# A change to a kernel

A Trainium2 kernel in raw Bass. Each change is traced through the code before it is run; then its result is given, and at the end why.

## The inputs

From the reference program:

~~~python
D_MODEL = 1024
BATCH = 1
SEQ = 256
DEPTH = 2
BLOCK = 128
HEAD_DIM = 64
N_HEADS_FOX = 16
N_HEADS_DIL = 16
WIDTH_FOX = N_HEADS_FOX * HEAD_DIM
WIDTH_DIL = N_HEADS_DIL * HEAD_DIM
DIL_PATTERNS = ((128, 1), (512, 4), (2048, 16))
N_HEADS_RET = 4
RET_QK_DIM = 256
RET_V_DIM = 512
RET_CHUNK = 128
ROT_BASE = 10000.0
EPS = 1e-6
NEG = -1e30
N_EVEN = (DEPTH + 1) // 2
N_ODD = DEPTH // 2
EVEN_IN = 4 * WIDTH_FOX + N_HEADS_FOX + 4 * WIDTH_DIL
EVEN_MIX = WIDTH_FOX + WIDTH_DIL
ODD_IN = 2 * N_HEADS_RET * RET_QK_DIM + 2 * N_HEADS_RET * RET_V_DIM
ODD_MIX = N_HEADS_RET * RET_V_DIM
f32 = jnp.float32
DEPTH_2 = 1
MIX_WIDTH = D_MODEL
SSM_WIDTH = MIX_WIDTH // 2
SSM_GROUP = 16
SSM_GROUPS = SSM_WIDTH // SSM_GROUP
SSM_STATE = 64
ATTN_WIDTH = MIX_WIDTH - SSM_WIDTH
N_Q_HEADS = ATTN_WIDTH // HEAD_DIM
N_KV_HEADS = 2
Q_PER_KV = N_Q_HEADS // N_KV_HEADS
KV_WIDTH = N_KV_HEADS * HEAD_DIM
IN_WIDTH = SSM_WIDTH + ATTN_WIDTH + 2 * KV_WIDTH
WINDOW = 128
NORM_EPS = 1e-6
def setup_inputs(seed=0):
    out = dict(first_inputs(seed))
    for name, value in second_inputs(seed + 1).items():
        if name != "x":
            out[name + "_2"] = value
    return out
def setup_inputs(seed=0):
    import zlib
    import numpy as np
    out = dict(_drawn_inputs(seed))
    spreads = {}
    factors = {'even_norm': 4.076,
     'ssm_lambda_re_2': 200.0,
     'b_glu_2': 5.949,
     'attn_sinks_2': 4.355,
     'odd_norm': 8.0,
     'ssm_lambda_im_2': 34.712,
     'ssm_log_dt_2': 36.872,
     'ssm_b_re_2': 47.72,
     'ssm_b_im_2': 48.4,
     'ssm_c_re_2': 48.368,
     'ssm_c_im_2': 48.184}
    for name, (base, spread) in spreads.items():
        noise = np.random.default_rng([zlib.crc32(name.encode()), seed]).standard_normal(out[name].shape)
        drawn = base * np.exp(spread * noise) if base else spread * noise
        out[name] = __import__('jax').numpy.asarray(drawn.astype(out[name].dtype))
    for name, factor in factors.items():
        out[name] = (out[name] * factor).astype(out[name].dtype)
    return out
~~~

## The kernel

This version passes the check below. Parts that the changes do not touch are left out, as marked.

~~~python
from contextlib import ExitStack
import numpy as np
import concourse.bass as bass
from concourse import mybir
F32 = mybir.dt.float32
F32R = mybir.dt.float32r
I32 = mybir.dt.int32
ACT = mybir.ActivationFunctionType
ALU = mybir.AluOpType
P = 128
S = 256
NB = S // P
D = 1024
KD = D // P
# ... lines 15 to 17 left out
RET_H, RET_QK, RET_V = 4, 256, 512
SSM_W, SSM_G, SSM_N, SSM_C = 512, 32, 64, 16
ST = SSM_G * SSM_N // P
CT = SSM_W // P
# ... lines 22 to 27 left out
BANK = 512
# ... lines 29 to 45 left out
def constant_tables():
# ... lines 47 to 54 left out
    half = RET_QK // 2
# ... lines 56 to 99 left out
def build(nc, t):
    chunks, n_units = weight_chunks()
    number = {name: c[3] for name, c in chunks.items()}
    last_unit = {name: c[0] + c[1] - 1 for name, c in chunks.items()}
    with ExitStack() as ctx:
        sem = lambda name: ctx.enter_context(nc.semaphore(name))
        sb = lambda name, shape, dt=F32: ctx.enter_context(nc.sbuf_tensor(name, shape, dt))
# ... lines 107 to 110 left out
        act_t = sb("act_t", [P, 16, S], F32R)
# ... lines 112 to 120 left out
        mixed = sb("mixed", [P, NB, D])
# ... lines 122 to 131 left out
        row_a, row_b = sb("row_a", [P, D]), sb("row_b", [P, D])
        ident = sb("ident", [P, P])
# ... lines 134 to 137 left out
        N_ROWS = 5 * KD + 3 * CT + 2 * ST
        rows = sb("rows", [P, P])
        col = sb("col", [P, N_ROWS])
        COL_EVEN, COL_ODD, COL_MIX, COL_FFN = 0, KD, 2 * KD, 3 * KD
# ... lines 142 to 145 left out
        sumsq, sumsq_b, rstd = sb("sumsq", [P, 18]), sb("sumsq_b", [P, 18]), sb("rstd", [P, 18])
# ... lines 147 to 169 left out
        junk = over("junk", 10240, [P, NB, D])
# ... lines 171 to 175 left out
        c_in = [sb("c_in_re", [P, CT, SSM_N]), sb("c_in_im", [P, CT, SSM_N])]
# ... lines 177 to 181 left out
        u_p = over("u_p", 0, [P, CT, STEP, NC])
# ... lines 183 to 186 left out
        gelu_hi, gelu_lo = over("gelu_hi", 5632, [P, CT, S], F32R), over("gelu_lo", 6656, [P, CT, S], F32R)
        ssm_a, ssm_b = over("ssm_a", 8192, [P, CT, 2, 4, NC]), over("ssm_b", 10240, [P, CT, 2, 4, NC])
        y_ssm = [ssm_b[:, ct, 0].rearrange("p q n -> p (q n)") for ct in range(CT)]
        ssm_out, gate_z = over("ssm_out", 1024, [P, NB, 512]), over("gate_z", 2048, [P, NB, 512])
        rope_tmp = over("rope_tmp", 7168, [P, 768])
        ff_hi, ff_lo = over("ff_hi", 0, [P, KF, S], F32R), over("ff_lo", 5632, [P, KF, S], F32R)
        down_out, down_junk = (big[:, i * 2048:(i + 1) * 2048].rearrange("p (b n) -> p b n", b=NB) for i in range(2))
        ff_raw = big[:, 4096:6144].rearrange("p (i g n) -> p i g n", i=2, g=2)
        ff_val = big[:, 6144:7168].rearrange("p (i n) -> p i n", i=2)
        ps = ctx.enter_context(nc.psum_tensor("ps", [P, 8 * BANK], F32))
        def bank(b, width=BANK, at=0):
            return ps[:, b * BANK + at:b * BANK + at + width]
        landed = [sem(f"unit_landed_{i}") for i in range(RING)]
        hi_ready, lo_ready, lo_ready_pool, unit_used = sem("hi_ready"), sem("lo_ready"), sem("lo_ready_pool"), sem("unit_used")
        drained = [sem("chunk_drained_even"), sem("chunk_drained_odd")]
        x_in, ident_in, rows_in, late_in, masks_in, wf_in, b_in_landed, c_in_landed, tables_in, params_in = sem("x_in"), sem("ident_in"), sem("rows_in"), sem("late_in"), sem("masks_in"), sem("wf_in"), sem("b_in_landed"), sem("c_in_landed"), sem("tables_in"), sem("params_in")
        row_a_in, row_b_in, out_stored = sem("row_a_in"), sem("row_b_in"), sem("out_stored")
        fills = sem("fills")
        squared, rstd_ready, rstd_in_ready = sem("squared"), sem("rstd_ready"), sem("rstd_in_ready")
# ... lines 206 to 212 stand in the diff
        ang_ready, trig_ready = sem("ang_ready"), sem("trig_ready")
        b_wide_ready, b_turned, b_ready = sem("b_wide_ready"), sem("b_turned"), sem("b_ready")
        c_wide_ready, c_turned, c_ready = sem("c_wide_ready"), sem("c_turned"), sem("c_ready")
        wf_hi_ready, wf_lo_ready, f_done, f_abs, f_exp, f_ln = (sem(n) for n in ("wf_hi_ready", "wf_lo_ready", "f_done", "f_abs", "f_exp", "f_ln"))
        cum_ready, v_block_ready = sem("cum_ready"), sem("v_block_ready")
        cum_stored, cum_spread, forget_bias_ready = sem("cum_stored"), sem("cum_spread"), sem("forget_bias_ready")
        scores, scored, exped, prob_turned, pv_done = (sem(n) for n in ("scores", "scored", "exped", "prob_turned", "pv_done"))
        prob_copied, prob_copied_act = sem("prob_copied"), sem("prob_copied_act")
        inv_ready, gate_scaled, heads_out = sem("inv_ready"), sem("gate_scaled"), sem("heads_out")
        wave_ready, wave_sin = sem("wave_ready"), sem("wave_sin")
        ret_scores, ret_decayed, ret_pv, ret_var, ret_scale, ret_centered, ret_out = (sem(n) for n in ("ret_scores", "ret_decayed", "ret_pv", "ret_var", "ret_scale", "ret_centered", "ret_out"))
        drive_done, drive_read, v_ready, scan_done, state_ready, y_done = (sem(n) for n in ("drive_done", "drive_read", "v_ready", "scan_done", "state_ready", "y_done"))
        b_pow_ready, c_pow_ready, lag_done, lag_copied, lag_ready, fade_ready = (sem(n) for n in ("b_pow_ready", "c_pow_ready", "lag_done", "lag_copied", "lag_ready", "fade_ready"))
        gelu_hi_ready, gelu_ready, gelu_lo_ready = sem("gelu_hi_ready"), sem("gelu_ready"), sem("gelu_lo_ready")
        rope_ready, qk_turned, qk_ready = sem("rope_ready"), sem("qk_turned"), sem("qk_ready")
        ret_stats = sem("ret_stats")
        sink_sum, sink_exped, y_attn_ready = sem("sink_sum"), sem("sink_exped"), sem("y_attn_ready")
        sig_ready, ssm_out_ready = sem("sig_ready"), sem("ssm_out_ready")
        ff_raw_ready, silu_ready, ff_ready, ff_hi_ready, ff_lo_ready, ff_part = sem("ff_raw_ready"), sem("silu_ready"), sem("ff_ready"), sem("ff_hi_ready"), sem("ff_lo_ready"), sem("ff_part")
        def ffn_result(c, g):
            at = (4 * (c % 2) + 2 * g) * BANK
            return ps[:, at:at + 2 * BANK].rearrange("p (m v n) -> p m v n", m=2, v=2)
        def result(name, width=BANK):
            if name[0] == "down":
                at = (4 + 2 * name[1]) * BANK
                return ps[:, at:at + 2 * BANK].rearrange("p (b n) -> p b n", b=2)
            n = number[name]
            return ps[:, (n % 2) * 2 * BANK:(n % 2) * 2 * BANK + 2 * BANK].rearrange("p (b n) -> p b n", b=2)[:, :, 0:width]
        def chunk_done(eng, name):
            eng.wait_ge(unit_used, last_unit[name] + 1)
        def chunk_drained(eng, name):
            n = number[name]
            eng.wait_ge(drained[n % 2], n // 2 + 1)
        def drain_sem(name):
            return drained[number[name] % 2]
# ... lines 248 to 262 left out
        def squared_count(i):
            return sum(2 * NB if n in SPLIT else NB for n in range(i + 1))
# ... lines 265 to 299 left out
        def _(sp_eng):
# ... lines 301 to 315 left out
            for b in range(NB):
                for c in range(2):
                    half = slice(c * 512, (c + 1) * 512)
                    sp_eng.wait_ge(h_ready, NB + 2 * b + c + 1)
                    sp_eng.dma_start(t["out"][b * P:(b + 1) * P, half], x[:, b, half]).then_inc(out_stored, 16)
            sp_eng.wait_ge(out_stored, 16 * 2 * NB)
        @block.gpsimd
        def _(pool):
# ... lines 324 to 335 left out
            def root(i, width):
                c = slice(2 * i, 2 * i + 2)
                pool.wait_ge(squared, squared_count(i))
# ... lines 339 to 341 left out
                nc.gpsimd.tensor_tensor(rstd[:, c], rstd[:, c], neg_half[:, 0:2], ALU.pow).then_inc(rstd_ready, 1)
# ... lines 343 to 346 left out
            pool.wait_ge(unit_used, FORGET_AT)
            pool.dma_start(wf[:, 0:KD * FOX_H].rearrange("p (k h) -> p k h", k=KD), w_even[:, :, even_at["fa"]:even_at["fa"] + FOX_H]).then_inc(wf_in, 16)
            pool.wait_ge(unit_used, PARAMS_AT)
# ... lines 350 to 370 left out
            def split_lo(i):
                u = lower_by_pool[i]
                pool.wait_ge(hi_ready, u + 1)
                nc.gpsimd.tensor_tensor(w_lo[:, u % RING, :], stage[:, u % RING, :], w_hi[:, u % RING, :].bitcast(F32), ALU.subtract).then_inc(lo_ready_pool, 1)
# ... lines 375 to 392 left out
            def waves(i):
                w = slice(8 * i, 8 * i + 8)
                TS, TT = nc.gpsimd.tensor_scalar, nc.gpsimd.tensor_tensor
# ... lines 396 to 500 left out
        def _(act):
            next_unit = [0]
            def split_hi(until):
                for u in range(next_unit[0], min(until, n_units)):
                    act.wait_ge(landed[u % RING], 16 * (u // RING + 1))
                    if u >= RING:
                        act.wait_ge(unit_used, u - RING + 1)
                    nc.scalar.activation(w_hi[:, u % RING, :], stage[:, u % RING, :], ACT.Copy).then_inc(hi_ready, 1)
                next_unit[0] = max(next_unit[0], min(until, n_units))
            def ahead(name):
                split_hi(last_unit[name] + 1 + AHEAD)
# ... lines 512 to 516 left out
            def squares(i, src, junk, sums=sumsq):
                for b in range(NB):
                    nc.scalar.activation(junk(b), src(b), ACT.Square, accum_out=sums[:, 2 * i + b:2 * i + b + 1]).then_inc(squared, 1)
            def squares_half(i, c, src):
                half = slice(c * 512, (c + 1) * 512)
                squares(i, lambda b: src[:, b, half], lambda b: junk[:, b, half], (sumsq, sumsq_b)[c])
            def hi_of_turned(first, tiles, at, gain):
                for k in range(tiles):
                    act.wait_ge(turned, first + (k | 1) + 1)
                    nc.scalar.activation(act_t[:, at + k, :], ps[:, 4 * BANK + ((at + k) % 8) * S:4 * BANK + ((at + k) % 8 + 1) * S], ACT.Copy,
                                         scale=col[:, gain + k:gain + k + 1]).then_inc(act_hi, 1)
            def out_and_turn(kind, i, first, gain):
                ahead((kind, 0))
                split_hi(chunks[(kind, 1)][0] + 4)
                chunk_drained(act, (kind, 0))
# ... lines 532 to 535 left out
                chunk_drained(act, (kind, 1))
                squares_half(i, 1, x)
                hi_of_turned(first + 4, 4, 4, gain + 4)
            def hi_of_ret(h):
                for b in range(2):
                    act.wait_ge(turned, 2 * KD + 8 + 2 * h + b + 1)
                    nc.scalar.activation(ret_hi[:, b, h, :, :], bank(ODD_TURN_BANKS[2 * h + b]).rearrange("p (k n) -> p k n", k=2), ACT.Copy).then_inc(act_hi, 1)
            def hi_of_wide(parts):
                for i in parts:
                    act.wait_ge(turned, KD + i + 1)
                    nc.scalar.activation(act_t[:, 2 * i:2 * i + 2, :], bank(EVEN_TURN_BANKS[i]).rearrange("p (k n) -> p k n", k=2), ACT.Copy).then_inc(act_hi, 1)
            act.dma_start(ident[:], t["ident"]).then_inc(ident_in, 16)
# ... lines 548 to 566 left out
            nc.scalar.activation(sm["cos"][:], sm["abs"][:], ACT.Sin, bias=half_pi[:], scale=-1.0).then_inc(trig_ready, 1)
            for half, kind in enumerate(("ga", "gb")):
                for c in range(2):
# ... lines 570 to 574 left out
                    ins.then_inc(drain_sem((kind, c)), 1)
                    if (kind, c) == ("gb", 0):
                        act.wait_ge(wf_in, 16)
                        act.wait_ge(fills, 1)
                        nc.scalar.activation(wf_hi[:], wf[:], ACT.Copy).then_inc(wf_hi_ready, 1)
# ... lines 580 to 583 left out
            def exponentials(n):
# ... lines 585 to 587 left out
                nc.scalar.activation(e[:, 256:384], e[:, 256:384], ACT.Exp, bias=neg_max[:, 0, n:n + 1], scale=-1.0,
                                     accum_out=den[:, 0, n:n + 1]).then_inc(exped, 1)
            def copy_prob_act(n):
# ... lines 591 to 593 left out
                nc.scalar.activation(prob_t[:, n % 2, :], bank(2 + n % 2, 384), ACT.Copy).then_inc(prob_copied_act, 1)
            for half in range(2):
                v = "va" if half == 0 else "vb"
                if half == 1:
                    for part in range(2):
# ... lines 599 to 602 left out
                        for i in range(4):
                            nc.scalar.activation(b_turn[:, 2 * part + i // 2, i % 2], bank(4 + i).rearrange("p (t n) -> p t n", t=CT), ACT.Copy).then_inc(b_ready, 1)
                for c in range(2):
# ... lines 606 to 614 left out
                    ins.then_inc(drain_sem((v, c)), 1)
# ... lines 616 to 629 left out
            for q in range(4):
                r = slice(32 * q, 32 * q + 32)
                nc.scalar.activation(lag[r, :, :, r].rearrange("p s t n -> p t s n"), ps[r, 7 * BANK:8 * BANK].rearrange("p (t s n) -> p t s n", t=CT, s=STEP),
                                     ACT.Copy).then_inc(lag_copied, 1)
            for c in range(4):
# ... lines 635 to 638 left out
                ins.then_inc(drain_sem(("rv", c)), 1)
            for c in range(4):
# ... lines 641 to 644 left out
                ins.then_inc(drain_sem(("rg", c)), 1)
# ... lines 646 to 651 left out
            for b in range(NB):
                act.wait_ge(h_ready, b + 1)
                nc.scalar.activation(junk[:, b, :], x[:, b, :], ACT.Square, accum_out=sumsq[:, 6 + b:7 + b]).then_inc(squared, 1)
# ... lines 655 to 658 left out
            nc.scalar.activation(cos_t, cos_t, ACT.Sin, bias=half_pi[:], scale=-1.0).then_inc(wave_sin, 1)
# ... lines 660 to 663 left out
            for b in range(NB):
                ins = nc.scalar.activation(qkv[:, b, 0:SINK_H, :], result(("sq", 0))[:, b, :].rearrange("p (h d) -> p h d", d=HD), ACT.Copy,
                                           scale=rstd_in_q[:, b:b + 1])
            ins.then_inc(drain_sem(("sq", 0)), 1)
            chunk_done(act, ("skv", 0))
            for b in range(NB):
                heads = result(("skv", 0), 256)[:, b, :].rearrange("p (h d) -> p h d", d=HD)
                nc.scalar.activation(qkv[:, b, K_AT:V_AT, :].rearrange("p (k r) d -> p k r d", r=2), heads[:, 0:KV_H, :].unsqueeze(2).to_broadcast([P, KV_H, 2, HD]),
                                     ACT.Copy, scale=rstd_in[:, b:b + 1])
                ins = nc.scalar.activation(qkv[:, b, V_AT:V_AT + KV_H, :], heads[:, KV_H:2 * KV_H, :], ACT.Copy, scale=rstd_in[:, b:b + 1])
            ins.then_inc(drain_sem(("skv", 0)), 1)
            act.wait_ge(qk_turned, 1)
            nc.scalar.activation(q_t[:, 0:2, :].rearrange("p m n -> p (m n)"), bank(2), ACT.Copy)
            act.wait_ge(qk_turned, 2)
            nc.scalar.activation(k_t[:], bank(1).rearrange("p (k n) -> p k n", k=2), ACT.Copy).then_inc(qk_ready, 1)
            act.wait_ge(qk_turned, 3)
            nc.scalar.activation(q_t[:, 2:4, :].rearrange("p m n -> p (m n)"), bank(3), ACT.Copy).then_inc(qk_ready, 1)
            for n in range(32, 41):
                if n in (33, 35, 37):
                    split_hi(next_unit[0] + 1)
# ... lines 684 to 690 left out
            hi_of_turned(3 * KD + 16, 4, 0, COL_GATTN)
            squares(4, lambda b: y_attn[:, b, :], lambda b: q_t[:, 2 * b:2 * b + 2, :].rearrange("p k n -> p (k n)"))
            def take_attn_half(c):
                ahead(("mix_attn", c))
                chunk_done(act, ("mix_attn", c))
                act.wait_ge(rstd_ready, 5)
                for b in range(NB):
                    ins = nc.scalar.activation(mixed[:, b, c * 512:(c + 1) * 512], result(("mix_attn", c))[:, b, :], ACT.Copy, scale=rstd[:, 8 + b:9 + b])
                ins.then_inc(drain_sem(("mix_attn", c)), 1)
            for ct in range(CT):
                act.wait_ge(y_done, ct // 2 + 1)
                natural = lambda v: v.rearrange("p (n j) -> p n j", j=STEP)
                y = y_of(ct).rearrange("p j n -> p n j")
                nc.scalar.activation(natural(gelu_hi[:, ct, :]), y, ACT.Gelu_apprx_tanh).then_inc(gelu_hi_ready, 1)
                nc.scalar.activation(natural(y_ssm[ct]), y, ACT.Gelu_apprx_tanh).then_inc(gelu_ready, 1)
            take_attn_half(0)
            ahead(("glu", 1))
            chunk_drained(act, ("glu", 1))
            nc.scalar.activation(gate_z[:], gate_z[:], ACT.Sigmoid).then_inc(sig_ready, 1)
            ahead(("mix_attn", 1))
# ... lines 711 to 724 stand in the diff
                act.wait_ge(ff_ready, c + 1)
                nc.scalar.activation(ff_hi[:, 2 * c:2 * c + 2, :], ff_val[:, c % 2, :].rearrange("p (k n) -> p k n", k=2), ACT.Copy).then_inc(ff_hi_ready, 1)
            for c in range(11):
                ahead(("ffn", c))
                for g in range(2):
                    act.wait_ge(unit_used, last_unit[("ffn", c)] + g)
                    nc.scalar.activation(ff_raw[:, c % 2, g, :].rearrange("p (m n) -> p m n", m=2), ffn_result(c, g)[:, :, 1, :], ACT.Copy).then_inc(ff_part, 1)
                act.wait_ge(ff_raw_ready, c + 1)
                nc.scalar.activation(ff_raw[:, c % 2, 0, :], ff_raw[:, c % 2, 0, :], ACT.Silu).then_inc(silu_ready, 1)
                if c >= 1:
                    ff_hi_of(c - 1)
            ff_hi_of(10)
            ahead(("down", 0))
            chunk_done(act, ("down", 0))
            for b in range(NB):
                ins = nc.scalar.activation(down_out[:, b, 0:512], result(("down", 0))[:, b, :], ACT.Copy, scale=rstd[:, 14 + b:15 + b])
            ins.then_inc(down_copied, 1)
            act.wait_ge(down_copied, 1)
            squares_half_down = lambda c, b, src, scale=1.0: nc.scalar.activation(down_junk[:, b, c * 512:(c + 1) * 512], src, ACT.Square, scale=scale,
                                                                                  accum_out=(sumsq, sumsq_b)[c][:, 16 + b:17 + b])
            for b in range(NB):
                squares_half_down(0, b, down_out[:, b, 0:512]).then_inc(squared, 1)
            ahead(("down", 1))
            for b in range(NB):
                act.wait_ge(block_done, b + 1)
                squares_half_down(1, b, result(("down", 1))[:, b, :], rstd[:, 14 + b:15 + b]).then_inc(block_squared, 1)
        @block.vector
        def _(dve):
            next_unit = [0]
            def split_lo(until):
                for u in range(next_unit[0], min(until, n_units)):
                    if u in lower_by_pool:
                        continue
                    dve.wait_ge(hi_ready, u + 1)
                    nc.vector.tensor_tensor(w_lo[:, u % RING, :], stage[:, u % RING, :], w_hi[:, u % RING, :].bitcast(F32), ALU.subtract).then_inc(lo_ready, 1)
                next_unit[0] = max(next_unit[0], min(until, n_units))
            def ahead(name):
                split_lo(last_unit[name] + 1 + AHEAD)
# ... lines 763 to 767 left out
            TT, TS, STT = nc.vector.tensor_tensor, nc.vector.tensor_scalar, nc.vector.scalar_tensor_tensor
# ... lines 769 to 780 left out
            def lo_of_turned(n_hi, tiles, at, gain, lo_at):
                for k in range(tiles):
                    dve.wait_ge(act_hi, n_hi + (k | 1) + 1)
                    src = ps[:, 4 * BANK + ((at + k) % 8) * S:4 * BANK + ((at + k) % 8 + 1) * S]
                    STT(act_t[:, lo_at + k, :], src, col[:, gain + k:gain + k + 1], act_t[:, at + k, :].bitcast(F32), ALU.mult, ALU.subtract).then_inc(act_lo, 1)
            def lo_of_wide(parts):
                for i in parts:
                    dve.wait_ge(act_hi, KD + i + 1)
                    TT(y_lo[:, 2 * i:2 * i + 2, :], bank(EVEN_TURN_BANKS[i]).rearrange("p (k n) -> p k n", k=2), act_t[:, 2 * i:2 * i + 2, :].bitcast(F32),
                       ALU.subtract).then_inc(act_lo, 1)
            def lo_of_ret(h):
                for b in range(2):
                    dve.wait_ge(act_hi, 2 * KD + 8 + 2 * h + b + 1)
                    TT(y_lo[:, 4 * h + 2 * b:4 * h + 2 * b + 2, :], bank(ODD_TURN_BANKS[2 * h + b]).rearrange("p (k n) -> p k n", k=2),
                       ret_hi[:, b, h, :, :].bitcast(F32), ALU.subtract).then_inc(act_lo, 1)
# ... lines 796 to 801 left out
            TT(col[:, COL_MIX:COL_MIX + KD], col[:, COL_MIX:COL_MIX + KD], col[:, COL_FINAL:COL_FINAL + KD], ALU.mult).then_inc(col_ready, 1)
# ... lines 803 to 834 left out
            STT(sm["abs"][:], sm["r"][:], -1.0, sm["r"][:], ALU.mult, ALU.max).then_inc(ang_ready, 1)
# ... lines 836 to 864 left out
            TT(wf_lo[:], wf[:], wf_hi[:].bitcast(F32), ALU.subtract).then_inc(wf_lo_ready, 1)
# ... lines 866 to 882 left out
            STT(f_neg, f_in, -1.0, f_in, ALU.mult, ALU.min).then_inc(f_abs, 1)
# ... lines 884 to 887 left out
            def take_heads(name, dst, c):
# ... lines 889 to 894 left out
                ins.then_inc(drain_sem((name, c)), 1)
# ... lines 896 to 930 left out
            for half in range(2):
# ... lines 932 to 938 left out
                for i in range(16 + 4):
# ... lines 940 to 942 left out
                    if i == 1:
                        chunk_done(dve, v)
                        TS(v0[:, 1, 512:1024], result(v)[:, 1, :], rstd[:, 1:2], None, ALU.mult).then_inc(v_block_ready, 1)
# ... lines 946 to 953 left out
            def out_and_turn(kind, n_hi, gain):
                for c in range(2):
                    if c == 0:
                        ahead((kind, 0))
                    else:
                        split_lo(chunks[(kind, 1)][0] + 6 + AHEAD)
                        dve.wait_ge(unit_used, chunks[(kind, 1)][0] + 6)
# ... lines 961 to 964 left out
                    TT(dst, result((kind, c)), dst, ALU.add).then_inc(drain_sem((kind, c)), 1)
# ... lines 966 to 976 left out
            for kind, dst in (("rq", q1), ("rk", k1)):
                for c in range(2):
# ... lines 979 to 992 left out
                    ins.then_inc(drain_sem((kind, c)), 1)
                    dve.wait_ge(drain_sem((kind, c)), number[(kind, c)] // 2 + 1)
# ... lines 995 to 1013 left out
            def ret_gate(h):
                chunk_drained(dve, ("rg", h))
# ... lines 1016 to 1042 left out
            for b in range(NB):
                ins = STT(x[:, b, :], x[:, b, :], rstd[:, 4 + b:5 + b], row_a[:], ALU.mult, ALU.mult)
                ins.then_inc(h_ready, 1)
# ... lines 1046 to 1050 left out
            def ssm_drive(ct):
# ... lines 1052 to 1057 left out
                TT(a[:, 1], a[:, 1], b[:, 0], ALU.subtract).then_inc(v_ready, 1)
# ... lines 1059 to 1082 left out
            ins.then_inc(drain_sem(("u", 0)), 1)
# ... lines 1084 to 1094 left out
            chunk_drained(dve, ("sq", 0))
            chunk_drained(dve, ("skv", 0))
            rope()
            ssm_scan(1)
            for i in range(8 + 3):
# ... lines 1100 to 1103 left out
                if i >= 8:
                    split_lo(next_unit[0] + 1)
# ... lines 1106 to 1117 left out
            lo_of_turned(3 * KD + 16, 4, 0, COL_GATTN, KD)
            for ct in range(CT):
                dve.wait_ge(gelu_ready, ct + 1)
                TT(gelu_lo[:, ct, :], y_ssm[ct], gelu_hi[:, ct, :].bitcast(F32), ALU.subtract).then_inc(gelu_lo_ready, 1)
            ahead(("mix_attn", 0))
            dve.wait_ge(row_b_in, 16)
            for c, dst in ((1, gate_z), (0, ssm_out)):
                ahead(("glu", c))
                chunk_done(dve, ("glu", c))
                for b in range(NB):
                    ins = TT(dst[:, b, :], result(("glu", c))[:, b, :], row_b[:, c * 512:(c + 1) * 512], ALU.add)
                ins.then_inc(drain_sem(("glu", c)), 1)
            chunk_drained(dve, ("glu", 0))
            dve.wait_ge(sig_ready, 1)
            TT(ssm_out[:], ssm_out[:], gate_z[:], ALU.mult).then_inc(ssm_out_ready, 1)
            ahead(("mix_attn", 1))
            lo_of_turned(3 * KD + 20, 4, 4, COL_GSSM, KD + 4)
            dve.wait_ge(rstd_ready, 6)
            dve.wait_ge(row_a_in, 32)
# ... lines 1137 to 1178 stand in the diff
            def ff_lo_of(c):
                dve.wait_ge(ff_hi_ready, c + 1)
                TT(ff_lo[:, 2 * c:2 * c + 2, :], ff_val[:, c % 2, :].rearrange("p (k n) -> p k n", k=2), ff_hi[:, 2 * c:2 * c + 2, :].bitcast(F32),
                   ALU.subtract).then_inc(ff_lo_ready, 1)
            for c in range(11):
                ahead(("ffn", c))
                if c == 0:
                    take_row(3)
                gate, value = (ff_raw[:, c % 2, g, :].rearrange("p (m n) -> p m n", m=2) for g in range(2))
                dve.wait_ge(ff_part, 2 * c + 1)
                then(TT(gate, ffn_result(c, 0)[:, :, 0, :], gate, ALU.add))
                TT(gate, gate, rstd_row[:].unsqueeze(1).to_broadcast([P, 2, S]), ALU.mult).then_inc(ff_raw_ready, 1)
                dve.wait_ge(ff_part, 2 * c + 2)
                TT(value, ffn_result(c, 1)[:, :, 0, :], value, ALU.add).then_inc(drain_sem(("ffn", c)), 1)
                if c >= 1:
                    ff_lo_of(c - 1)
            ff_lo_of(10)
            for c in range(2):
                ahead(("down", c))
            dve.wait_ge(row_b_in, 32)
            for b in range(NB):
                dve.wait_ge(block_squared, b + 1)
                then(STT(down_out[:, b, 512:1024], result(("down", 1))[:, b, :], rstd[:, 14 + b:15 + b], row_b[:, 512:1024], ALU.mult, ALU.mult))
                dve.wait_ge(down_scaled, 1)
                dve.wait_ge(rstd_ready, 10 + b)
                for c in range(2):
                    half = slice(c * 512, (c + 1) * 512)
                    STT(x[:, b, half], down_out[:, b, half], rstd[:, 16 + b:17 + b], x[:, b, half], ALU.mult, ALU.add).then_inc(h_ready, 1)
        @block.tensor
        def _(pe):
            mm = nc.tensor.matmul
            def turn_rows(src, kts, at, first_kt=0):
                for k in range(kts):
                    for b in range(NB):
                        o = 4 * BANK + ((at + k) % 8) * S + b * P
                        ins = nc.tensor.transpose(ps[:, o:o + P], src(b, first_kt + k), ident[:])
                    ins.then_inc(turned, 1)
# ... lines 1216 to 1223 left out
            def turn_wide(parts):
                for i in parts:
                    pe.wait_ge(heads_out, i // 2 + 1)
                    if i == 4:
                        pe.wait_ge(act_lo, KD + 2)
# ... lines 1229 to 1233 left out
                    ins.then_inc(turned, 1)
            def turn_ret(h):
                pe.wait_ge(ret_out, h + 1)
                if h >= 2:
                    pe.wait_ge(act_lo, 2 * KD + 8 + 2 * (h - 1))
                for i in range(2 * h, 2 * h + 2):
# ... lines 1240 to 1244 left out
                    ins.then_inc(turned, 1)
            def start_chunk(name):
                n = number[name]
                if n >= 2:
                    pe.wait_ge(drained[n % 2], n // 2)
            def unit_of(name, j):
                u = chunks[name][0] + j
                pe.wait_ge(hi_ready, u + 1)
                per = chunks[name][2]
                view = lambda w: w[:, u % RING, :].rearrange("p (t n) -> p t n", t=per)
                return view(w_hi), view(w_lo)
            def lower_there(name, j):
                wait_lower(pe, chunks[name][0] + j)
            always = (lambda k: None, lambda k: None)
            def tokens_unit(name, j, a_hi, a_lo, k_tiles, there=always):
                per = chunks[name][2]
                hi, lo = unit_of(name, j)
                out = result(name, UNIT // per)
                tok = [slice(b * P, (b + 1) * P) for b in range(NB)]
# ... lines 1264 to 1276 left out
                ins.then_inc(unit_used, 1)
            def channels_unit(name, j, k_tiles, columns, there=always):
                hi, lo = unit_of(name, j)
# ... lines 1280 to 1293 left out
                ins.then_inc(unit_used, 1)
            def ffn_unit(name, j, there=always):
                hi, lo = unit_of(name, j)
# ... lines 1297 to 1308 left out
                ins.then_inc(unit_used, 1)
            x_hi = lambda k: act_t[:, k, :]
            x_lo = lambda k: act_t[:, KD + k, :]
# ... lines 1312 to 1320 left out
            def after_lo(count):
                return lambda k: pe.wait_ge(act_hi, count + k + 1), lambda k: pe.wait_ge(act_lo, count + k + 1)
            def keep_busy(n, at=7):
                for _ in range(n):
                    mm(bank(at, P), ones[:], ones[:], start=True, stop=True)
# ... lines 1326 to 1329 left out
            nc.tensor.transpose(ps[:, 0:N_ROWS], rows[0:N_ROWS, :], ident[0:N_ROWS, 0:N_ROWS]).then_inc(col_turned, 1)
# ... lines 1331 to 1364 left out
            def attend(first, heads, q_of, k_of, v_of, scores_made=0, between=lambda i, part: None, values_there=lambda: None):
                for i in range(scores_made - 2, heads + 1):
# ... lines 1367 to 1379 left out
                    if i >= 1:
# ... lines 1381 to 1390 left out
                        mm(bank(out, HD, col_at), e[:, 2 * P:3 * P], v_of(i - 1, 0), start=True, stop=True).then_inc(pv_done, 1)
                    between(i, 1)
            def values_and_attention(half):
# ... lines 1394 to 1398 left out
                for j in range(4):
                    if j == 3:
                        for name in ((v, 0), (("qa", "qb")[half], 1), (("ka", "kb")[half], 0), (("ka", "kb")[half], 1)):
                            chunk_drained(pe, name)
                        scores_of_pair(16 * half, (q_of(0), q_of(1)), (k_of(0), k_of(1)))
                    tokens_unit((v, 1), j, x_hi, x_lo, KD)
                def values_there():
                    chunk_drained(pe, (v, 1))
                    pe.wait_ge(v_block_ready, half + 1)
# ... lines 1408 to 1427 left out
            def wide_out(kind, lo_before, hi_of, late=lambda c, j: None):
                for c in range(2):
                    name = (kind, c)
                    start_chunk(name)
                    for j in range(8):
                        late(c, j)
                        if (c, j) == (1, 6):
                            chunk_drained(pe, (kind, 0))
                            turn_x(0)
                        tokens_unit(name, j, hi_of, lambda k: y_lo[:, k, :], 16, (lambda k: pe.wait_ge(act_hi, lo_before + k // 2 + 1), lambda k: pe.wait_ge(act_lo, lo_before + k // 2 + 1)))
# ... lines 1438 to 1442 left out
            for j in range(4):
                if j == 1:
                    chunk_drained(pe, ("even_out", 1))
# ... lines 1446 to 1475 left out
            def ret_values_of(h):
                chunk_drained(pe, ("rv", h))
# ... lines 1478 to 1484 left out
                mm(bank(hi_rows), e[:, 2 * P:3 * P], v1[:, 1, vv], start=False, stop=True).then_inc(ret_pv, 1)
            for step, name in enumerate(RET_STEPS):
                start_chunk(name)
                for j in range(chunks[name][1]):
                    tokens_unit(name, j, x_hi, x_lo, KD)
                    if 1 <= step <= RET_H and j == 0:
                        if step == 1:
                            for made in (("rq", 0), ("rq", 1), ("rk", 0), ("rk", 1)):
                                chunk_drained(pe, made)
# ... lines 1494 to 1503 left out
            for j in range(4):
                if j == 1:
                    chunk_drained(pe, ("odd_out", 1))
                    turn_x(4)
                channels_unit(("u", 0), j, KD, plain, after_lo(2 * KD + 16))
            def ssm_drives():
                chunk_drained(pe, ("u", 0))
# ... lines 1511 to 1517 left out
            def ssm_lags(ct):
                pe.wait_ge(drive_read, CT)
# ... lines 1520 to 1546 left out
            q_pair = lambda m, b: nc.tensor.transpose(ps[:, 2 * BANK + m * S + b * P:2 * BANK + m * S + (b + 1) * P], heads_of(b, 2 * m), ident[:])
# ... lines 1548 to 1551 left out
            for m in range(KV_H):
                for b in range(NB):
                    ins = nc.tensor.transpose(bank(1, P, m * S + b * P), heads_of(b, K_AT + 2 * m), ident[:])
# ... lines 1555 to 1567 left out
            rows_of = lambda i: slice((i % 2) * HD, (i % 2 + 1) * HD)
            attend(32, 8, lambda i: q_t[rows_of(i), i // 2, :], lambda i: k_t[rows_of(i), i // 4, :],
                   lambda i, b: qkv[:, b, V_AT + i // 4, :], 0, ssm_between)
            ssm_states(3)
            pe.wait_ge(y_attn_ready, 1)
            turn_rows(lambda b, k: y_attn[:, b, k * P:(k + 1) * P], 4, 0)
            def mix_part(kind, c, at, there=always):
                start_chunk((kind, c))
                for j in range(2):
                    tokens_unit((kind, c), j, lambda k: x_hi(at + k), lambda k: x_lo(at + k), CT, there)
            mix_part("mix_attn", 0, 0, after_lo(3 * KD + 16))
            for c in (1, 0):
                name = ("glu", c)
                start_chunk(name)
                for j in range(2):
                    tokens_unit(name, j, lambda k: gelu_hi[:, k, :], lambda k: gelu_lo[:, k, :], CT,
                                (lambda k: pe.wait_ge(gelu_hi_ready, k + 1), lambda k: pe.wait_ge(gelu_lo_ready, k + 1)))
# ... lines 1585 to 1619 stand in the diff
                    chunk_drained(pe, ("mix_ssm", 1))
                if c == 1:
                    pe.wait_ge(row_taken, 4)
                for j in range(4):
                    ffn_unit(("ffn", c), j, after_lo(3 * KD + 24) if c == 0 else always)
                    if (c, j) == (0, 2):
                        row_of_diag()
            for c in range(2):
                name = ("down", c)
                start_chunk(name)
                for j in range(KF // 2 - c * DOWN_LAST):
                    tokens_unit(name, j, lambda k: ff_hi[:, k, :], lambda k: ff_lo[:, k, :], KF, (lambda k: pe.wait_ge(ff_hi_ready, k // 2 + 1), lambda k: pe.wait_ge(ff_lo_ready, k // 2 + 1)))
            for b in range(NB):
                tok = slice(b * P, (b + 1) * P)
                for j in range(KF // 2 - DOWN_LAST, KF // 2):
                    hi, lo = unit_of(name, j)
                    lower_there(name, j)
                    for i in range(2):
                        k = 2 * j + i
                        passes = ((ff_hi[:, k, tok], hi[:, i, :]), (ff_hi[:, k, tok], lo[:, i, :]), (ff_lo[:, k, tok], hi[:, i, :]))
                        for n, (left, right) in enumerate(passes):
                            ins = mm(result(name)[:, b, :], left, right, start=False, stop=(k == KF - 1 and n == 2))
# ... lines 1642 to 1648 left out
_MATRIX = {
    "x": (S, D), "even_w_in": (D, 8208), "even_w_out": (2048, D), "odd_w_in": (D, 6144), "odd_w_out": (2048, D),
    "w_in_2": (D, 1280), "w_glu_2": (512, 1024), "w_out_2": (D, D), "w_gate_up_2": (D, 2 * DFF), "w_down_2": (DFF, D),
# ... lines 1652 to 1673 left out
~~~

## The check

Each version is built for the chip and then run in the instruction-level simulator with its race detector on. The run must end, and the outputs must be finite and agree with the reference within bounds. A version can fail by a data race, a semaphore race, a deadlock, NaN or inf, wrong values, a read of memory that it has not written, or a refusal by the build. The simulator fills memory that was never written with NaN and refuses most reads of bytes that still belong to an earlier tile.

## Change 1, to the kernel above

~~~diff
--- before.py
+++ after.py
@@ -206,7 +206,7 @@
         diag_ready, row_done, row_taken, mixed_ready = sem("diag_ready"), sem("row_done"), sem("row_taken"), sem("mixed_ready")
         down_scaled, down_copied, block_done, block_squared, mix_block, block_mean = sem("down_scaled"), sem("down_copied"), sem("block_done"), sem("block_squared"), sem("mix_block"), sem("block_mean")
         turned, act_hi, act_lo = sem("turned"), sem("act_hi"), sem("act_lo")
-        x_ready, h_ready, mix_gained = sem("x_ready"), sem("h_ready"), sem("mix_gained")
+        x_ready, x_turned, h_ready, mix_gained, first_hi, first_lo = (sem(n) for n in ("x_ready", "x_turned", "h_ready", "mix_gained", "first_hi", "first_lo"))
         dve_step, act_step, pool_step = sem("dve_step"), sem("act_step"), sem("pool_step")
         col_turned, col_ready = sem("col_turned"), sem("col_ready")
         ldt_ready, dt_ready, mdt_ready, mag_ready = sem("ldt_ready"), sem("dt_ready"), sem("mdt_ready"), sem("mag_ready")
@@ -711,14 +711,24 @@
             hi_of_turned(3 * KD + 20, 4, 4, COL_GSSM)
             squares(5, lambda b: ssm_out[:, b, :], lambda b: gate_z[:, b, :])
             take_attn_half(1)
-            ahead(("mix_ssm", 0))
-            for c in range(2):
-                for b in range(NB):
-                    act.wait_ge(mixed_ready, 2 * c + b + 1)
-                    half = slice(c * 512, (c + 1) * 512)
-                    nc.scalar.activation(junk[:, b, half], mixed[:, b, half], ACT.Square, scale=D**-0.5, accum_out=(sumsq, sumsq_b)[c][:, 12 + b:13 + b]).then_inc(squared, 1)
+            split_hi(last_unit[("mix_ssm", 1)] + 1)
+            def mix_squares(c, b):
+                act.wait_ge(mixed_ready, 2 * b + c + 1)
+                half = slice(c * 512, (c + 1) * 512)
+                nc.scalar.activation(junk[:, b, half], mixed[:, b, half], ACT.Square, scale=D**-0.5, accum_out=(sumsq, sumsq_b)[c][:, 12 + b:13 + b]).then_inc(squared, 1)
+            def hi_of_block(b, made):
+                for k in range(KD):
+                    act.wait_ge(x_turned, KD * b + (k | 1) + 1)
+                    o = 4 * BANK + k * S + b * P
+                    nc.scalar.activation(act_t[:, k, b * P:(b + 1) * P], ps[:, o:o + P], ACT.Copy, scale=col[:, COL_FFN + k:COL_FFN + k + 1]).then_inc(made, 1)
+            mix_squares(0, 0)
+            mix_squares(1, 0)
+            mix_squares(0, 1)
+            split_hi(last_unit[("mix_ssm", 1)] + 3)
+            hi_of_block(0, first_hi)
+            mix_squares(1, 1)
+            hi_of_block(1, act_hi)
             ahead(("mix_ssm", 1))
-            hi_of_turned(3 * KD + 24, KD, 0, COL_FFN)
             act.wait_ge(x_ready, 2 * NB)
             squares(7, lambda b: x[:, b, :], lambda b: junk[:, b, :])
             def ff_hi_of(c):
@@ -1137,42 +1147,48 @@
             halves = (slice(0, 512), slice(512, 1024))
             def mix_sum(c, b):
                 STT(mixed[:, b, halves[c]], result(("mix_ssm", c))[:, b, :], rstd[:, 10 + b:11 + b], mixed[:, b, halves[c]], ALU.mult, ALU.add).then_inc(mixed_ready, 1)
+            gained = (ssm_out, gate_z)
             def mix_gain(c, b):
-                dve.wait_ge(squared, squared_count(5) + 2 * c + b + 1)
-                return TT(mixed[:, b, halves[c]], mixed[:, b, halves[c]], row_a[:, halves[c]], ALU.mult)
+                dve.wait_ge(mixed_ready, 2 * b + c + 1)
+                TT(gained[c][:, b, :], mixed[:, b, halves[c]], row_a[:, halves[c]], ALU.mult).then_inc(drain_sem(("mix_ssm", c)) if b == 1 else mix_gained, 1)
             def mix_mean(b):
-                dve.wait_ge(squared, squared_count(5) + 2 + b + 1)
+                dve.wait_ge(squared, squared_count(5) + 2 * b + 2)
                 c = slice(12 + b, 13 + b)
                 STT(sumsq[:, c], sumsq[:, c], EPS, sumsq_b[:, c], ALU.add, ALU.add).then_inc(block_mean, 1)
             def x_add(c, b):
                 dve.wait_ge(rstd_ready, 7 + b)
-                STT(x[:, b, halves[c]], mixed[:, b, halves[c]], rstd[:, 12 + b:13 + b], x[:, b, halves[c]], ALU.mult, ALU.add).then_inc(x_ready, 1)
-            ahead(("mix_ssm", 0))
-            chunk_drained(dve, ("mix_attn", 0))
+                if b == 1:
+                    chunk_drained(dve, ("mix_ssm", c))
+                else:
+                    dve.wait_ge(mix_gained, c + 1)
+                STT(x[:, b, halves[c]], gained[c][:, b, :], rstd[:, 12 + b:13 + b], x[:, b, halves[c]], ALU.mult, ALU.add).then_inc(x_ready, 1)
+            def lo_of_block(b, hi_made, n_hi, made):
+                for k in range(KD):
+                    dve.wait_ge(hi_made, n_hi + (k | 1) + 1)
+                    o, tok = 4 * BANK + k * S + b * P, slice(b * P, (b + 1) * P)
+                    STT(act_t[:, KD + k, tok], ps[:, o:o + P], col[:, COL_FFN + k:COL_FFN + k + 1], act_t[:, k, tok].bitcast(F32), ALU.mult, ALU.subtract).then_inc(made, 1)
+            split_lo(last_unit[("mix_ssm", 1)] + 1)
+            for c in range(2):
+                chunk_drained(dve, ("mix_attn", c))
+                dve.wait_ge(mix_block, c + 1)
+                mix_sum(c, 0)
+                mix_gain(c, 0)
+            mix_mean(0)
             chunk_done(dve, ("mix_ssm", 0))
-            for b in range(NB):
-                mix_sum(0, b)
-            mix_gain(0, 0)
-            mix_gain(0, 1).then_inc(drain_sem(("mix_ssm", 0)), 1)
-            chunk_drained(dve, ("mix_attn", 1))
-            dve.wait_ge(mix_block, 1)
-            mix_sum(1, 0)
-            mix_gain(1, 0).then_inc(mix_gained, 1)
-            mix_mean(0)
+            mix_sum(0, 1)
+            mix_gain(0, 1)
+            x_add(0, 0)
+            x_add(1, 0)
+            split_lo(last_unit[("mix_ssm", 1)] + 2)
+            lo_of_block(0, first_hi, 0, first_lo)
             chunk_done(dve, ("mix_ssm", 1))
             mix_sum(1, 1)
-            chunk_drained(dve, ("mix_ssm", 0))
-            dve.wait_ge(mix_gained, 1)
-            x_add(0, 0)
+            mix_gain(1, 1)
             mix_mean(1)
-            x_add(1, 0)
-            mix_gain(1, 1).then_inc(drain_sem(("mix_ssm", 1)), 1)
-            chunk_drained(dve, ("mix_ssm", 1))
+            split_lo(last_unit[("mix_ssm", 1)] + 3)
             x_add(0, 1)
             x_add(1, 1)
-            lo_of_turned(3 * KD + 24, 4, 0, COL_FFN, KD)
-            split_lo(next_unit[0] + 1)
-            lo_of_turned(3 * KD + 28, 4, 4, COL_FFN + 4, KD + 4)
+            lo_of_block(1, act_hi, 3 * KD + 24, act_lo)
             split_lo(last_unit[("ffn", 0)] + 1)
             dve.wait_ge(rstd_ready, 9)
             spread(rstd[:, 14:16])
@@ -1585,35 +1601,41 @@
             mix_part("mix_attn", 1, 0)
             pe.wait_ge(ssm_out_ready, 1)
             turn_rows(lambda b, k: ssm_out[:, b, k * P:(k + 1) * P], 4, 4)
-            mix_part("mix_ssm", 0, 4, after_lo(3 * KD + 20))
-            name = ("mix_ssm", 1)
-            start_chunk(name)
-            for b in range(NB):
-                tok = slice(b * P, (b + 1) * P)
-                out = result(name)[:, b, :]
-                for j in range(2):
-                    hi, lo = unit_of(name, j)
-                    for i in range(2):
-                        k = 2 * j + i
-                        mm(out, x_hi(4 + k)[:, tok], hi[:, i, :], start=(k == 0), stop=False)
-                        mm(out, x_lo(4 + k)[:, tok], hi[:, i, :], start=False, stop=False)
-                    lower_there(name, j)
-                    for i in range(2):
-                        k = 2 * j + i
-                        ins = mm(out, x_hi(4 + k)[:, tok], lo[:, i, :], start=False, stop=(k == CT - 1))
-                    if b == 1:
-                        ins.then_inc(unit_used, 1)
-                if b == 0:
-                    ins.then_inc(mix_block, 1)
-            for b in range(NB):
-                keep_busy((6, 3)[b], (7, 0)[b])
+            def turn_block(b):
                 for k in range(KD):
                     if k % 4 == 0:
                         pe.wait_ge(x_ready, 2 * b + k // 4 + 1)
                     o = 4 * BANK + k * S + b * P
-                    ins = nc.tensor.transpose(ps[:, o:o + P], x[:, b, k * P:(k + 1) * P], ident[:])
-                    if b == 1:
-                        ins.then_inc(turned, 1)
+                    nc.tensor.transpose(ps[:, o:o + P], x[:, b, k * P:(k + 1) * P], ident[:]).then_inc(x_turned, 1)
+            for c in range(2):
+                start_chunk(("mix_ssm", c))
+            hi_there, lo_there = after_lo(3 * KD + 20)
+            for b in range(NB):
+                tok = slice(b * P, (b + 1) * P)
+                for c in range(2):
+                    name = ("mix_ssm", c)
+                    out = result(name)[:, b, :]
+                    for j in range(2):
+                        hi, lo = unit_of(name, j)
+                        for k in range(2 * j, 2 * j + 2):
+                            hi_there(k)
+                            mm(out, x_hi(4 + k)[:, tok], hi[:, k % 2, :], start=(k == 0), stop=False)
+                        for k in range(2 * j, 2 * j + 2):
+                            lo_there(k)
+                            mm(out, x_lo(4 + k)[:, tok], hi[:, k % 2, :], start=False, stop=False)
+                        lower_there(name, j)
+                        for k in range(2 * j, 2 * j + 2):
+                            ins = mm(out, x_hi(4 + k)[:, tok], lo[:, k % 2, :], start=False, stop=(k == CT - 1))
+                        if b == 1:
+                            ins.then_inc(unit_used, 1)
+                        if (b, c, j) == (1, 1, 0):
+                            turn_block(0)
+                    if b == 0:
+                        ins.then_inc(mix_block, 1)
+            chunk_drained(pe, ("mix_ssm", 0))
+            keep_busy(9, number[("mix_ssm", 0)] % 2 * 2)
+            pe.wait_ge(first_lo, KD)
+            turn_block(1)
             for c in range(11):
                 start_chunk(("ffn", c))
                 if c == 0:
~~~

### Trace

**Step 1. The hunks.**
- Semaphores: `x_turned`, `first_hi` and `first_lo` are added.
- ACT: `split_hi(last_unit[("mix_ssm", 1)] + 1)` replaces `ahead(("mix_ssm", 0))`. Squares run token block by block, and `hi_of_block` writes half-columns of `act_t` tiles 0-7. `turned` gives way to `x_turned`.
- DVE: `mix_gain` writes to `gained = (ssm_out, gate_z)` instead of in place. Sums, gains, adds and `lo_of_block` are reordered by block, and the `split_lo` points move.
- PE: both mix_ssm chunks run block by block. `turn_block(0)` is placed inside chunk 1, then come a drain wait, `keep_busy(9, ...)` and `turn_block(1)`. Banks 0-3 and 4-7 are touched.

**Step 2. Chunk numbers and banks.** Let N be mix_ssm 0 and N+1 mix_ssm 1, with f the first unit. Each chunk has two units: f, f+1 and f+2, f+3. By `result`, mix_ssm 0 has banks 2p and 2p+1 (one per b), and mix_ssm 1 has 2q and 2q+1. Does starting both chunks early overwrite anything? `start_chunk` waits for N-2 and N-1 to be drained. By the PE order those are glu 0 (DVE) and mix_attn 1 (ACT in `take_attn_half(1)`). ACT reaches that drain needing only `turned`, `rstd_ready` 5 and units already made, so the early starts are ordered and do not block.

**Step 3. PE against DVE in banks 0-3.** PE writes 2p, 2q, 2p+1, 2q+1 in that order. `mix_block` becomes 1 after 2p and 2 after 2q, and DVE waits for `c + 1`. While DVE reads 2p, PE is at 2q, 2p+1 or 2q+1. `mix_sum(0,1)` waits for `unit_used` f+2 and reads 2p+1 while PE is at 2q+1. `mix_sum(1,1)` waits for f+4 and reads 2q+1 while PE may run `keep_busy` on 2p. That bank's last reader, `mix_sum(0,0)`, precedes `mix_gain(0,1)`, whose drain PE waits for. No bank is shared at one time.

**Step 4. Accumulation.** Does `turn_block(0)`, issued at (b,c,j) = (1,1,0), break the open group in 2q+1? Its targets start at `4 * BANK`, and first_mm clears only the written bank. The group resumes with k=2, `start=False`, on bits still set. Each group has k=0 with start and k=3 last. Operand `hi[:, k % 2, :]` gives 0,1,0,1, the same as the former i.

**Step 5. mixed_ready and squared.** Sums come in the order (0,0),(1,0),(0,1),(1,1), giving 1,2,3,4. Both consumers wait for `2*b+c+1`: 1,2,3,4. ACT squares run in that same order. `mix_mean(0)` waits for base+2, both halves of block 0; `mix_mean(1)` waits for base+4. ACT is FIFO, so the counts identify the instructions. `mixed` is no longer overwritten by the gain, so removing the gain's wait on `squared` exposes nothing.

**Step 6. The new gained buffers.** Could `mix_gain(0,0)` overwrite ssm_out while ACT squares it or PE turns it, or `mix_gain(1,0)` meet ACT's junk writes to gate_z? DVE earlier passes `dve.wait_ge(rstd_ready, 6)`. The sixth root follows `squared_count(5)`, and so both `squares(5)` instructions. The PE transposes precede the `turned` counts behind the `act_hi` that `lo_of_turned(3 * KD + 20, ...)` waited for. Both buffers are [P, 2, 512], matching halves. Later, ff_hi tiles 4-11 cover 1024..3071; they follow DVE's ffn work, which is after every `x_add`. Readers: `x_add(c,0)` waits for `mix_gained` c+1, and `x_add(c,1)` waits for the drain that `mix_gain(c,1)` increments. These also cover the DVE read-after-write that the Trainium skill says DRAIN does not make safe.

**Step 7. act_t reuse.** `hi_of_block(0)` writes tiles 0-7, columns 0:128, while PE still needs tiles 4-7 for c=1, j=1, b=1. That matmul reads `tok` 128:256, so the columns are disjoint. All b=0 matmuls precede the transposes, and the skill has matmuls completing in order, so `x_turned` covers them. DVE's earlier reads of these tiles lie behind the `act_lo` 3*KD+24 that PE waited for. `lo_of_block(0)` writes tiles 8-15, columns 0:128, under the same chain. Block 1 follows `turn_block(1)`, after every mix matmul.

**Step 8. Banks 4-7.** Old contents: PE has waited for `act_lo` 3*KD+24, so DVE reads there are finished. For k=0, ACT waits for `x_turned` 2, so both transposes of bank 4 are done; k=3 waits for 4, k=7 for 8. DVE waits for `first_hi` 2, 4, 6, 8, by which time ACT has left that bank. Block 1 transposes the same banks only after `first_lo` 8. Then `x_turned` 10..16 and `act_hi` 3*KD+26..3*KD+32 repeat the pattern. Block 0 columns survive, since first_mm clears only bits.

**Step 9. ffn consumption.** `after_lo(3 * KD + 24)` sees only block 1 counts. Block 0 writes are earlier on the same FIFO engines, so they are covered. `act_hi` and `act_lo` still rise by 8, as before. No printed line waits for `turned` above the former base.

**Step 10. Hang through the ring.** ACT's `split_hi` to f+3 needs `unit_used` f+4-RING, satisfied if RING is at least 4. Units f+4 and f+5 come after `mix_squares(0,1)` and need at most f+6-RING. PE reaches f+3 without ACT's block 0 turn, so RING of 3 would suffice there. DVE `split_lo(+2)` needs `hi_ready` f+5, which ACT makes before `hi_of_block(0)`. RING, AHEAD and `lower_by_pool` are left out.

**Step 11. Cyclic waits.** Chain: b=0 matmuls, sums, squares, `mix_mean(0)`, Pool root, `x_add(0,0)` and `(1,0)`, then `turn_block(0)`, `first_hi`, `first_lo`. PE waits inside chunk 1 for `x_ready` 1 and 2, while DVE before them wants only f+2, already incremented. DVE waits for f+4 only after `lo_of_block(0)`, and PE gives it without needing `first_lo`. ACT's `mix_squares(1,1)` follows `hi_of_block(0)` and depends on `mix_sum(1,1)`, after f+4. Then `rstd_ready` 8, `x_ready` 3 and 4, and `turn_block(1)`. No cycle is printed. Pool's order of unit splits against the block roots is left out; a Pool split of f+6 or later before the roots would matter.

**Step 12. Remaining places.** Junk halves and sumsq columns 12 and 13 are distinct per call, and DVE updates column 12 only after both its squares. `squares(7)` still waits for `x_ready` 4. Drain increments on each parity stay ordered, mix_attn 1 before mix_ssm 1. The new PSUM reads have one PSUM input each. Three more semaphores remain below the 256 on the core, of which some are reserved, on the visible list.

**Step 13. Weighing.** The riskiest new access is `hi_of_block(0)` writing act_t amid open block 1 matmuls; the `b * P:(b + 1) * P` columns with the `x_turned` wait close it. The gained buffers are closed by `rstd_ready` 6. Residual doubt lies in Pool's hidden order and the ring depth, which would hang. The forecast is a pass.

Verdict before the run: it passes the check (chance of passing: 84 in 100).

### Result

The version passed the check. It also gave the right result on a Trainium2 chip.

## Why change 1 passed

A near version failed with a data race:

~~~text
PsumBankConflict: PSUM bank conflict (core 0): Activation READ(ps) and the earlier PE WRITE(ps) both use PSUM bank 4, partitions 0-31, and nothing orders them: the earlier instruction is PE instruction #3542 and engine Activation is only synchronized with PE instructions through #3541.
Prior Instruction I-7899 :  PE Matmult out=[dt.float32@ps_set+2304:[[4096, 128], [1, 128]]] in=[dt.float32@ident_set:[[128, 128], [1, 128]], dt.float32@x_set+128:[[2048, 128], [1, 128]]] start_tensor_calc=True stop_tensor_calc=True is_transpose=True tile_size=(128, 128) tile_position=(0, 0)  update:S[x_turned]++1
[cut]
~~~

From that version to this one:

~~~diff
--- before.py
+++ after.py
@@ -719,5 +719,5 @@
             def hi_of_block(b, made):
                 for k in range(KD):
-                    act.wait_ge(x_turned, KD * b + k + 1)
+                    act.wait_ge(x_turned, KD * b + (k | 1) + 1)
                     o = 4 * BANK + k * S + b * P
                     nc.scalar.activation(act_t[:, k, b * P:(b + 1) * P], ps[:, o:o + P], ACT.Copy, scale=col[:, COL_FFN + k:COL_FFN + k + 1]).then_inc(made, 1)
@@ -1165,5 +1165,5 @@
             def lo_of_block(b, hi_made, n_hi, made):
                 for k in range(KD):
-                    dve.wait_ge(hi_made, n_hi + k + 1)
+                    dve.wait_ge(hi_made, n_hi + (k | 1) + 1)
                     o, tok = 4 * BANK + k * S + b * P, slice(b * P, (b + 1) * P)
                     STT(act_t[:, KD + k, tok], ps[:, o:o + P], col[:, COL_FFN + k:COL_FFN + k + 1], act_t[:, k, tok].bitcast(F32), ALU.mult, ALU.subtract).then_inc(made, 1)
@@ -1635,4 +1635,5 @@
             chunk_drained(pe, ("mix_ssm", 0))
             keep_busy(9, number[("mix_ssm", 0)] % 2 * 2)
+            pe.wait_ge(first_lo, KD)
             turn_block(1)
             for c in range(11):
~~~

The near version broke in bank 4, the first of the transpose banks 4 to 7. Each holds two k tiles of `S` columns, so two transposes per token block share a bank. In the near version ACT waited for `KD * b + k + 1`. At k=0, b=0 that is 1, reached after PE #3541, while PE #3542 writes `ps+2304`. That is 2048+256, the k=1 tile of bank 4. The message names exactly this: ACT reads bank 4 while synchronized only through #3541. With `(k | 1) + 1` ACT waits for 2, then 4, 6 and 8, so both transposes of the bank are complete.

DVE waits for `n_hi + (k | 1) + 1`, so ACT has finished both of its reads of the bank. `pe.wait_ge(first_lo, KD)` states outright that `turn_block(1)` follows DVE's reads of block 0. The `x_ready` 3 wait inside `turn_block(1)` already stands behind those reads in DVE's queue, since `x_add(0, 1)` is issued after `lo_of_block(0, ...)`. Both lines concern the same kind of hazard, but the message names neither pair; their separate effect is not run. The PSUM skill page supplies the rule: two engines may not access one bank and quadrant at once, whichever columns they touch. The former `hi_of_turned` and `lo_of_turned` had the same `(k | 1) + 1`. The chip run gave the right result.

The trace in hindsight. The forecast was right. Step 8 decided it: it tested the waits at k=0, 3 and 7, and the `first_lo` 8 wait before block 1. Step 7 is false where it says "PE still needs tiles 4-7 for c=1, j=1, b=1". `turn_block(0)` follows j=0, and j=1 runs k=2 and 3, so the hi tiles still needed are 6 and 7. The disjoint columns keep its conclusion. Step 10 rested on the left-out `RING` and `lower_by_pool`, and step 11 on Pool's left-out order. The pass settles that no hang arises there with the real values. Step 13 named the act_t columns as the riskiest access, whereas the near version broke on the shared bank of step 8, which the trace had closed.

To carry over. When transposes are regrouped by token block and several tiles share a PSUM bank, check that each reader waits for the last write into that bank and that the next block's writes wait for the last reader.
